# A change to a kernel

A Trainium2 kernel in Tile. Each change is traced through the code before it is run; then its result is given, and at the end why.

## The inputs

From the reference program:

~~~python
D_MODEL = 1024
BATCH = 1
SEQ = 256
DEPTH = 2
GRID_W = 64
CTX_LEN = 256
N_BRANCH = 3
BRANCH_W = 512
POOL_WINDOWS = (2, 4, 8, 16)
POOL_GROUPS = 4
POOL_GW = BRANCH_W // POOL_GROUPS
RWKV_HEADS = 8
RWKV_HD = BRANCH_W // RWKV_HEADS
DECAY_LORA = 32
ICLR_LORA = 32
GATE_LORA = 96
GN_EPS = 64e-5
NAT_HEADS = 8
NAT_HD = BRANCH_W // NAT_HEADS
NAT_KH_MAX = 8
NAT_KW = 16
NAT_SCALE = NAT_HD ** -0.5
D_FF = 2816
N_EXPERTS = 8
TOP_K = 2
N_DENSE = (DEPTH + 1) // 2
N_MOE = DEPTH // 2
RMS_EPS = 1e-6
IN_RWKV = 3 * BRANCH_W + 2 * DECAY_LORA + 2 * ICLR_LORA + GATE_LORA
OFF_RWKV = BRANCH_W
OFF_Q = OFF_RWKV + IN_RWKV
OFF_K = OFF_Q + BRANCH_W
OFF_V = OFF_K + BRANCH_W
OFF_GATE = OFF_V + BRANCH_W
IN_TOTAL = OFF_GATE + N_BRANCH * D_MODEL
kernel_name = 'hybrid_pool_rwkv7_nat_moe_dit'
~~~

The reference program's inputs, by name, type and shape:

~~~text
x: float32 [1, 256, 1024]
c: float32 [1, 1024]
ctx: float32 [1, 256, 1024]
c_ctx: float32 [1024]
w_mod: float32 [2, 1024, 6144]
b_mod: float32 [2, 6144]
norm_mix_g: float32 [2, 1024]
norm_ffn_g: float32 [2, 1024]
w_in: float32 [2, 1024, 6880]
pool_w: float32 [2, 4, 128, 128]
pool_scale: float32 [2, 512]
shift_mu: float32 [2, 2, 1760]
decay_w0: float32 [2, 2, 512]
decay_w2: float32 [2, 2, 32, 512]
iclr_a0: float32 [2, 2, 512]
iclr_a2: float32 [2, 2, 32, 512]
key_kk: float32 [2, 512]
key_ka: float32 [2, 512]
bonus_rk: float32 [2, 8, 64]
gn_g: float32 [2, 512]
gn_b: float32 [2, 512]
gate_g2: float32 [2, 96, 512]
nat_qn_g: float32 [2, 64]
nat_kn_g: float32 [2, 64]
nat_rpb: float32 [2, 8, 15, 31]
w_branch: float32 [2, 3, 512, 1024]
w_out: float32 [2, 1024, 1024]
ffn_w1: float32 [1, 1024, 2816]
ffn_w3: float32 [1, 1024, 2816]
ffn_w2: float32 [1, 2816, 1024]
router: float32 [1, 1024, 8]
moe_w1: float32 [1, 8, 1024, 2816]
moe_w3: float32 [1, 8, 1024, 2816]
moe_w2: float32 [1, 8, 2816, 1024]
~~~

## The kernel

This version passes the check below. Parts that the changes do not touch are left out, as marked.

~~~python
import math
from contextlib import ExitStack
import numpy as np
import concourse.bass as bass
import concourse.tile as tile
from concourse import mybir
from concourse._compat import with_exitstack
F32 = mybir.dt.float32
F32R = mybir.dt.float32r
I32 = mybir.dt.int32
AF = mybir.ActivationFunctionType
OP = mybir.AluOpType
AX = mybir.AxisListType
PSUM = bass.MemoryType.PSUM
DRAM = bass.MemoryType.DRAM
D = 1024
KD = 8
# ... lines 18 to 20 left out
KF = 22
NE = 8
FCH = [(0, 512), (512, 512), (1024, 512), (1536, 512), (2048, 512), (2560, 256)]
DECAY_C = math.exp(-0.5)
NEG = -1.0e30
V_PSC, V_MUP, V_MUN, V_W0, V_A0, V_KKK, V_KKA, V_BON, V_GNG, V_GNB, V_QN, V_KN, V_BMOD, V_NG = (
    0, 4, 18, 32, 40, 48, 52, 56, 60, 64, 68, 69, 70, 118)
V_N = 134
T_LO, T_GLO, T_K, T_R, T_V, T_Q, T_AK, T_AV, T_ZP, T_ZG = 0, 1, 2, 6, 10, 14, 18, 22, 26, 30
N_IN = 54
C_ID, C_MSK, C_I2, C_OB, C_ON, C_SEL, C_HC = 0, 128, 256, 320, 448, 576, 578
# ... lines 32 to 46 stand in the diff
        self.dbg = dbg or {}
        self.nlo = 0
        self.raw_bufs = None
        self.cpool = ctx.enter_context(tc.tile_pool(name="consts", bufs=1))
        self.dram = ctx.enter_context(tc.tile_pool(name="dr", bufs=1, space=DRAM))
        nc = self.nc
        cst = self.cpool.tile([128, C_N], F32, name="cst")
        nc.sync.dma_start(cst, I["cst"])
        self.cst = cst
        self.ident = cst[:, C_ID:C_ID + 128]
        self.mask = cst[:, C_MSK:C_MSK + 128]
        self.i2 = cst[:, C_I2:C_I2 + 64]
        self.ob = cst[:, C_OB:C_OB + 128]
        self.ones = cst[:, C_ON:C_ON + 128]
        hb = self.cpool.tile([8, 4, 128], F32R, name="hb")
        with tc.tile_pool(name="hb0", bufs=1) as hp:
            hb0 = hp.tile([8, 4, 128], F32, name="hb0")
            nc.sync.dma_start(hb0, I["heads"])
            nc.vector.tensor_copy(hb, hb0)
        self.hb = hb
        self.vec = []
        for l in range(2):
            v = self.cpool.tile([128, V_N], F32, name=f"vec{l}")
# ... lines 70 to 75 stand in the diff
    def psum(self, name, **banks):
        self.banks = banks
        self.ps = self.tc.tile_pool(name=f"ps{name}", bufs=1, space=PSUM, reuse_waits="tile")
        return self.ps
    def bank(self, tag, n):
        t = self.psp.tile([128, 512], F32, name=tag, tag=tag, bufs=self.banks[tag])
        return t[:, :n]
    def mm(self, n=512):
        return self.bank("mm", n)
    def sm(self, n=512):
        return self.bank("sm", n)
    def ch(self, n=512):
        return self.bank("ch", n)
    def u(self, n=512, dt=F32):
        t = (self.up if n == 512 else self.vp).tile([128, n], dt, name="u", tag=f"u{n}")
# ... lines 91 to 97 left out
    def split(self, hi, lo, src, hi_eng="act", lo_eng="dve"):
        nc = self.nc
        if hi_eng == "act":
            nc.scalar.copy(hi, src)
# ... lines 102 to 105 left out
    def wload(self, src, n, lo_eng=None, hi_eng="act"):
        raw = self.wp.tile([128, self.wn], F32, name="wraw", tag="wraw", bufs=self.raw_bufs)
        self.nc.sync.dma_start(raw[:, :n], src)
        hi = self.wp.tile([128, self.wn], F32R, name="whi", tag="whi")
        lo = self.wp.tile([128, self.wn], F32R, name="wlo", tag="wlo")
        if lo_eng is None:
# ... lines 112 to 115 left out
    def mm3(self, ps, parts):
        nc = self.nc
        n = len(parts)
        for i, (wh, wl, xh, xl) in enumerate(parts):
# ... lines 120 to 122 left out
    def rsqrt(self, src, n, scale, eps, floor=None):
        nc = self.nc
        x, y, t = (self.tiny.tile([128, n], F32, name="rs", tag="rs") for _ in range(3))
        if floor is None:
            nc.vector.tensor_scalar(x, src, scale, eps, op0=OP.mult, op1=OP.add)
# ... lines 128 to 130 left out
        nc.vector.tensor_scalar(y.bitcast(I32), t.bitcast(I32), -1.0, float(0x5F3759DF), op0=OP.mult, op1=OP.add)
        for _ in range(3):
            nc.vector.scalar_tensor_tensor(t, y, -0.5, y, op0=OP.mult, op1=OP.mult)
            nc.vector.tensor_tensor(t, t, x, op=OP.mult)
            nc.vector.scalar_tensor_tensor(y, t, 1.5, y, op0=OP.add, op1=OP.mult)
        return y
    def head_rsqrt(self, sq, n, scale, eps, floor=None):
        nc = self.nc
        nt = n // 128
        ss = self.sm(8 * nt)
        for c in range(4):
            for t in range(nt):
                nc.tensor.matmul(ss[:, 8 * t + 2 * c:8 * t + 2 * c + 2], sq[c][:, 128 * t:128 * t + 128],
                                 self.cst[:, C_HC:C_HC + 2], start=True, stop=True)
        y = self.rsqrt(ss, 8 * nt, scale, eps, floor)
        tp = self.sm(n)
        for t in range(nt):
            nc.tensor.transpose(tp[0:8, 128 * t:128 * t + 128], y[:, 8 * t:8 * t + 8], self.ident)
        hi, lo = (self.tiny.tile([8, 512], F32R, name="rh", tag="rh", bufs=4)[:, :n] for _ in range(2))
        self.split(hi, lo, tp[0:8, :], "act", "dve")
        return hi, lo
    def head_rows(self, rs, c, n):
        ps = self.sm(n)
# ... lines 154 to 166 left out
    def mod_part(self, l, j):
        nc = self.nc
        m = self.cpool.tile([128, KD, 2], F32, name=f"mod{l}_{j}")
        b = self.vec[l][:, V_BMOD + 8 * j:V_BMOD + 8 * j + 8]
        for half in range(2):
            ch = 2 * j + half
            ps = self.mm()
            for q in range(4):
                w = self.wp.tile([128, 2, 512], F32, name="wraw", tag="wraw", bufs=self.raw_bufs)
                nc.sync.dma_start(w, self.I["w_mod"][l, ch, :, 1024 * q:1024 * q + 1024])
                for kk in range(2):
                    g = 2 * (q % 2) + kk
                    nc.tensor.matmul(ps[32 * g:32 * g + 32, :], self.cs[:, 2 * q + kk, :], w[:, kk, :],
                                     start=q < 2, stop=q >= 2, tile_position=(0, 32 * g))
            row = self.scr()
            nc.scalar.copy(row, ps)
            pt = self.sm(8)
# ... lines 184 to 187 left out
            nc.vector.tensor_tensor(m[:, f0:f0 + 4], pt.rearrange("p (k i) -> p k i", i=2),
                                    b[:, f0:f0 + 4].unsqueeze(2).to_broadcast([128, 4, 2]), op=OP.add)
            yield 6.0
        if j in (1, 4):
            g = self.vec[l][:, V_NG + 8 * (j // 3):V_NG + 8 * (j // 3) + 8]
            nc.vector.tensor_scalar(m, m, 1.0, None, op0=OP.add)
            nc.vector.tensor_tensor(m, m, g.unsqueeze(2).to_broadcast([128, KD, 2]), op=OP.mult)
# ... lines 195 to 197 left out
    def norm_mod(self, x, l, which, lo, n, alloc, keep=False):
        nc = self.nc
        nt = n // 128
        ss = self.sm(KD * nt)
        for k in range(KD):
            sq = self.scr(n)
            nc.scalar.activation(sq, x[k], AF.Square)
            for t in range(nt):
                nc.tensor.matmul(ss[:, KD * t + k:KD * t + k + 1], sq[:, 128 * t:128 * t + 128], self.ones[:, 0:1],
                                 start=True, stop=True)
        s1 = self.tiny.tile([128, nt], F32, name="rs", tag="rs")
        nc.vector.tensor_reduce(s1, ss.rearrange("p (t k) -> p t k", k=KD), axis=AX.X, op=OP.add)
        r1 = self.rsqrt(s1, nt, 1.0 / D, 1e-6)
        dg = self.scr(n)
        rs = self.sm(n)
        for t in range(nt):
            s = slice(128 * t, 128 * t + 128)
# ... lines 215 to 217 left out
        res, full = [], []
        for k in range(KD):
            t = alloc(n, F32) if keep else self.scr(n)
            nc.vector.tensor_tensor(t, x[k], rs, op=OP.mult)
            for c0 in range(lo, lo + n, 256):
                i = 0 if c0 >= 256 else 1
                s = slice(c0 - lo, c0 - lo + 256)
                nc.vector.tensor_scalar(t[:, s], t[:, s], A[:, k, i:i + 1], B[:, k, i:i + 1],
                                        op0=OP.mult, op1=OP.add)
# ... lines 227 to 229 left out
            res.append((hi, lw))
            full.append(t)
        return (res, full) if keep else res
    def scr(self, n=512, dt=F32):
        t = self.sp.tile([128, n], dt, name="scr", tag="scr")
        return t
    def in_tile(self, l, j, full):
        hi, lo = self.wload(self.I["w_in"][l, j], 1024)
        n = 512 if full else 256
        ps = self.mm(n)
        s = slice(512 - n, 512)
# ... lines 241 to 243 left out
    def shifted(self, l, j, ps, pool, out=None):
        nc = self.nc
        v = self.vec[l]
        z = out if out is not None else pool(512, F32)
        nc.scalar.activation(z, ps, AF.Copy, scale=self.mu0[:, j:j + 1])
        z2, p2 = z.rearrange("p (s t) -> p s t", s=2), ps.rearrange("p (s t) -> p s t", s=2)
        nc.vector.scalar_tensor_tensor(z2[:, :, 1:], p2[:, :, :255], v[:, V_MUP + j:V_MUP + j + 1],
                                       z2[:, :, 1:], op0=OP.mult, op1=OP.add)
        nc.vector.scalar_tensor_tensor(z2[:, :, :255], p2[:, :, 1:], v[:, V_MUN + j:V_MUN + j + 1],
                                       z2[:, :, :255], op0=OP.mult, op1=OP.add)
# ... lines 254 to 261 left out
    def rwkv_front(self, l):
        nc, I, v = self.nc, self.I, self.vec[l]
        sv = self.sp_small
        self.mu0 = sv.tile([128, 14], F32, name="mu0")
        nc.vector.tensor_tensor(self.mu0, v[:, V_MUP:V_MUP + 14], v[:, V_MUN:V_MUN + 14], op=OP.add)
        nc.vector.tensor_scalar(self.mu0, self.mu0, -1.0, 1.0, op0=OP.mult, op1=OP.add)
        kah = sv.tile([128, 4], F32, name="kah")
        nc.vector.tensor_scalar(kah, v[:, V_KKA:V_KKA + 4], 0.5, None, op0=OP.mult)
        ka1 = sv.tile([128, 4], F32, name="ka1")
        nc.vector.tensor_scalar(ka1, kah, -1.0, 1.0, op0=OP.mult, op1=OP.add)
        hwa = sv.tile([128, 16], F32, name="hwa")
        nc.vector.tensor_scalar(hwa, v[:, V_W0:V_W0 + 16], 0.5, None, op0=OP.mult)
        lw = self.stp.tile([128, 512], F32, name="lw", bufs=1)
        scm = self.stp.tile([128, 512], F32, name="scm", bufs=1)
        nc.sync.dma_start(scm, I["starts"])
        nc.sync.dma_start(lw, I["lora"][l])
        self.g2 = sv.tile([96, 512], F32, name="g2")
        nc.sync.dma_start(self.g2, I["gate_g2"][l])
        self.gc = [sv.tile([128, 4, 8], F32, name=f"gc{d}") for d in range(2)]
        lo = self.shifted(l, 0, self.in_tile(l, T_LO, True), self.kz)
        nc.scalar.activation(lo[0:64, :], lo[0:64, :], AF.Tanh)
        yield 6.0
        def half_tanh(c, d, i):
            e, b = 64 * i + 32 * d, 8 * i + 4 * d + c
            ps = self.ch()
            nc.tensor.matmul(ps, lw[e:e + 32, 128 * c:128 * c + 128], lo[e:e + 32, :], start=True, stop=True,
                             tile_position=(e, 0))
# ... lines 289 to 292 left out
        for c in range(4):
            kc = self.shifted(l, 2 + c, self.in_tile(l, T_K + c, True), self.kz)
            kz.append(kc)
            kk = self.kz()
            nc.scalar.activation(kk, kc, AF.Square, scale=v[:, V_KKK + c:V_KKK + c + 1])
            kn.append(kk)
            yield 6.0
# ... lines 300 to 303 left out
        for c in range(4):
# ... lines 305 to 307 left out
            yield 6.0
            vc = self.shifted(l, 10 + c, self.in_tile(l, T_V + c, True), self.scr1)
            yield 6.0
            bz = []
            for d in range(2):
                st = self.stp.tile([128, 8, 5, 64], F32, name="st", tag="st")
                sw, sa = half_tanh(c, d, 0), half_tanh(c, d, 1)
                nc.gpsimd.tensor_scalar(sw, sw, 0.5, 0.5, op0=OP.mult, op1=OP.add)
                cs = self.scr1()
                nc.vector.tensor_tensor_scan(cs, scm, sw, 0.0, op0=OP.mult, op1=OP.add)
# ... lines 318 to 323 left out
                nc.vector.tensor_scalar(kd, sa, kah[:, c:c + 1], ka1[:, c:c + 1], op0=OP.mult, op1=OP.add)
                nc.vector.tensor_tensor(self.order(kd, 0), self.order(kd, 0), self.order(kc, d), op=OP.mult)
                s4 = lambda i, p=slice(0, 128): st[p, :, i, :].rearrange("p (s n) j -> p s n j", s=2)
                o4 = lambda a: self.c4(self.order(a, d))
                n4 = lambda a: self.c4(self.order(a, 0))
                H = (slice(0, 64), slice(64, 128))
                for p, i in zip(H, (2, 3)):
                    nc.vector.tensor_tensor(s4(i, p), n4(kd)[p], n4(iG)[p], op=OP.mult)
                nc.vector.scalar_tensor_tensor(iG, sa, 1.0, iG, op0=OP.add, op1=OP.mult)
                for p, i in zip(H, (3, 2)):
                    nc.vector.scalar_tensor_tensor(s4(i, p), n4(iG)[p], -0.5, o4(kk)[p], op0=OP.mult, op1=OP.mult)
                nc.vector.tensor_tensor(st[:, :, 1, 1:].rearrange("p (s n) j -> p s n j", s=2),
                                        n4(G)[:, :, :, :63], o4(kk)[:, :, :, 1:], op=OP.mult)
                nc.gpsimd.tensor_copy(st[:, :, 1, 0].rearrange("p (s n) -> p s n", s=2), o4(kk)[:, :, :, 0])
                nc.scalar.copy(s4(4), o4(vc))
                nc.gpsimd.tensor_tensor(s4(0), n4(G), o4(rc), op=OP.mult)
                nc.gpsimd.tensor_tensor(self.order(kd, 0), self.order(kd, 0), self.order(rc, d), op=OP.mult)
                bz.append(kd)
                lp = self.ch()
                l3 = lp.rearrange("p (n j) -> p n j", j=64)
                for n in range(8):
                    for hh, b in ((0, 3), (64, 2)):
                        nc.tensor.matmul(l3[hh:hh + 64, n, :], st[hh:hh + 64, n, b, :], st[hh:hh + 64, n, 1, :],
                                         start=True, stop=True, tile_position=(hh, hh))
                ls = self.scr1()
                nc.vector.tensor_tensor(ls.rearrange("p (n j) -> p n j", j=64), l3,
# ... lines 350 to 356 stand in the diff
            nc.vector.tensor_scalar(rkb, self.ob, v[:, V_BON + c:V_BON + c + 1], None, op0=OP.mult)
            nc.vector.tensor_tensor(self.order(bz[0], 0), self.order(bz[0], 0), self.order(bz[1], 1), op=OP.add)
            bp = self.ch()
            nc.tensor.matmul(bp, rkb, bz[0], start=True, stop=True)
            nc.vector.tensor_tensor(vc, bp, vc, op=OP.mult)
            nc.sync.dma_start(self.bonus[c], vc)
            yield 2.0
        glo = self.shifted(l, 1, self.in_tile(l, T_GLO, True), self.u)
        nc.scalar.activation(glo[0:96, :], glo[0:96, :], AF.Tanh, scale=0.5)
        nc.gpsimd.tensor_scalar(glo[0:96, :], glo[0:96, :], 0.5, 0.5, op0=OP.mult, op1=OP.add)
        self.glo = glo
        yield 6.0
    def kz(self, n=512, dt=F32):
        t = self.kzp.tile([128, n], dt, name="kz", tag="kz")
        return t
    def scr1(self, n=512, dt=F32):
        t = self.s1.tile([128, n], dt, name="s1", tag="s1")
# ... lines 374 to 413 stand in the diff
            c0 = 0 if need_o else 64
            for hh, p, q in H:
                g = self.ch()
                for c in range(4):
                    nc.tensor.matmul(g[:, 128 * c + c0:128 * c + 128],
                                     st[p, c, 2:4, :].rearrange("p a b -> p (a b)"),
                                     st[p, c, c0 // 64:2, :].rearrange("p a b -> p (a b)"),
                                     start=True, stop=True, tile_position=(p.start, 0))
                nc.vector.tensor_tensor(G[:, hh, :, c0:], g.rearrange("p (c x) -> p c x", c=4)[:, :, c0:],
                                        self.mask[:, c0:].unsqueeze(1).to_broadcast([128, 4, 128 - c0]), op=OP.mult)
            yield 2.0
            for hh, p, q in H:
                g = self.ch()
                idt = self.ident[p, p]
                for c in range(4):
                    nc.tensor.transpose(g[:, 64 * c:64 * c + 64], st[p, c, 2:4, :].rearrange("p a b -> p (a b)"), idt)
                for c in range(4):
                    nc.tensor.matmul(g[p, 256 + 64 * c:320 + 64 * c], st[p, c, 4, :], idt, start=True, stop=True,
                                     tile_position=(p.start, p.start))
                g4 = g.rearrange("p (x c j) -> p x c j", x=2, c=4)
                nc.scalar.copy(BK[:, hh], g4[:, 0])
                nc.scalar.copy(XV[p, hh], g4[p, 1])
            yield 2.0
            yp = self.ch(256)
            for c in range(4):
                for hh, p, q in H:
                    nc.tensor.matmul(yp[q, 64 * c:64 * c + 64], G[p, hh, c, 64:], XV[p, hh, c, :],
                                     start=True, stop=S is None, tile_position=(p.start, q.start))
                    if S is not None:
                        nc.tensor.matmul(yp[q, 64 * c:64 * c + 64], st[p, c, 1, :], S[p, c, :],
                                         start=False, stop=True, tile_position=(p.start, q.start))
            Y = pl.tile([128, 4, 64], F32, name="Y", tag="Y")
            nc.vector.tensor_copy(Y, yp.rearrange("p (c j) -> p c j", c=4))
            yield 2.0
            xp = self.ch(256)
            for c in range(4):
                for hh, p, q in H:
                    nc.tensor.matmul(xp[q, 64 * c:64 * c + 64], tt[q, c, :], Y[q, c, :],
                                     start=True, stop=True, tile_position=(q.start, q.start))
            x3 = xp.rearrange("p (c j) -> p c j", c=4)
            nc.vector.tensor_copy(XV[64:128, 0], x3[64:128])
            nc.scalar.copy(XV[0:64, 1], x3[0:64])
            yield 2.0
            if n < 7:
                sp = self.ch(256)
                for c in range(4):
                    for hh, p, q in H:
# ... lines 461 to 467 stand in the diff
                else:
                    nc.vector.tensor_tensor(nS, s3, S, op=OP.add)
                    nc.vector.tensor_tensor(nS, nS, gb, op=OP.mult)
            if need_o:
                op = self.ch(256)
                for c in range(4):
                    for hh, p, q in H:
                        if S is not None:
                            nc.tensor.matmul(op[p, 64 * c:64 * c + 64], S[p, c, :], st[p, c, 0, :],
                                             start=True, stop=False, tile_position=(p.start, p.start))
                        nc.tensor.matmul(op[p, 64 * c:64 * c + 64], XV[:, hh, c, :], G[:, hh, c, :64],
                                         start=S is None, stop=True, tile_position=(0, p.start))
# ... lines 480 to 489 stand in the diff
        nc, v = self.nc, self.vec[l]
        s = slice(512 - n, 512)
        sqs = []
        for c in range(4):
            w = self.wkv[c]
            mu = self.sm(n)
            nc.tensor.matmul(mu, self.ob, w, start=True, stop=True)
            nc.vector.scalar_tensor_tensor(w, mu, -1.0 / 64, w, op0=OP.mult, op1=OP.add)
            sq = self.ht(n)
            nc.scalar.activation(sq, w, AF.Square)
            sqs.append(sq)
        rs = self.head_rsqrt(sqs, n, 1.0 / 64, 64e-5)
        for c in range(4):
# ... lines 503 to 506 left out
            nc.vector.scalar_tensor_tensor(w, w, v[:, V_GNB + c:V_GNB + c + 1], bo, op0=OP.add, op1=OP.add)
            gp = self.sm(n)
            nc.tensor.matmul(gp, self.g2[:, 128 * c:128 * c + 128], self.glo[0:96, s], start=True, stop=True)
            nc.vector.tensor_tensor(w, w, gp, op=OP.mult)
    def head_norm(self, l, t0, full, gain, scale, eps):
        nc = self.nc
        n = 512 if full else 256
        ts, sqs = [], []
        for c in range(4):
            ps = self.in_tile(l, t0 + c, full)
# ... lines 517 to 520 left out
            ts.append(t)
            sqs.append(sq)
            yield 6.0 * n / 512
# ... lines 524 to 526 left out
        yield 3.0
        return ts
    def attention(self, l, c, full, qs, ks):
        nc, v = self.nc, self.vec[l]
        nq = 512 if full else 256
        q, k = qs[c], ks[c]
        vz = self.scr()
        nc.scalar.copy(vz, self.in_tile(l, T_AV + c, True))
        vp = self.sm()
        for t in range(4):
            nc.tensor.transpose(vp[:, 128 * t:128 * t + 128], vz[:, 128 * t:128 * t + 128], self.ident)
        vt = self.u()
        nc.vector.tensor_copy(vt, vp)
        yield 6.0
        out = self.u(nq)
        for lat in ((0, 1) if full else (1,)):
            nk = 512 if lat else 256
# ... lines 544 to 550 stand in the diff
                    nc.tensor.matmul(sp, q[p, q0 + 128 * qt:q0 + 128 * qt + 128], k[p, :nk], start=True, stop=True,
                                     tile_position=(64 * hh, 0))
                    if lat:
                        bt = self.ap_.tile([128, 256], F32, name="bt", tag="bt")
                        nc.sync.dma_start(bt, self.I["bias"][l, 2 * c + hh, qt])
                        nc.vector.tensor_tensor(sp[:, 256:], sp[:, 256:], bt, op=OP.add)
                    mx = self.ap_.tile([128, 2], F32, name="mx", tag="mx")
                    nc.vector.tensor_reduce(mx[:, 0:1], sp, axis=AX.X, op=OP.max, negate=True)
                    pr = self.scr(nk)
# ... lines 560 to 566 stand in the diff
                    for t in range(nk // 128):
                        nc.tensor.matmul(op[p, 128 * qt:128 * qt + 128], vt[:, 128 * t + 64 * hh:128 * t + 64 * hh + 64],
                                         pt[:, t], start=t == 0, stop=t == nk // 128 - 1, tile_position=(0, 64 * hh))
                nc.vector.tensor_copy(out[p, q0:q0 + 256], op[p, :])
                yield 5.0
        self.nat[c] = out
    def pool_branch(self, l, full):
        nc, v = self.nc, self.vec[l]
        n = 512 if full else 256
# ... lines 576 to 578 left out
        for g in range(4):
            ps = self.in_tile(l, T_ZP + g, full)
            win = 2 << g
            h = win // 2
            iv = self.pb.tile([128, 256], F32, name="iv", tag="iv", bufs=1)
            nc.sync.dma_start(iv, self.I["pinv"][g])
            t = self.scr(n)
            for i in range(ns):
                z = self.pb.tile([128, 272], F32, name="z", tag="z")
                nc.gpsimd.memset(z[:, 0:8], 0.0)
                nc.gpsimd.memset(z[:, 264:272], 0.0)
                nc.scalar.copy(z[:, 8:264], ps[:, 256 * i:256 * i + 256])
                cur, m, w = z, 272, 1
                while w < win:
                    nxt = self.pb.tile([128, 272], F32, name="z", tag="z")
                    nc.gpsimd.tensor_tensor(nxt[:, :m - w], cur[:, :m - w], cur[:, w:m], op=OP.add)
# ... lines 595 to 598 left out
            pp = self.sm(n)
# ... lines 600 to 603 left out
            yield 6.5
    def branch_split(self, tiles, n):
        res = []
        for t in tiles:
            hi = self.u(n, F32R)
            lo = self.u(n, F32R)
            self.split(hi, lo, t, "act", "pool")
            res.append((hi, lo))
        return res
    def gate_tile(self, l, b, f, full, pool):
        g = pool(512 if full else 256)
        self.nc.scalar.activation(g, self.in_tile(l, T_ZG + 8 * b + f, full), AF.Tanh, scale=0.5)
        return g
    def merge_branch(self, l, b, br, f, full, gate, acc):
        nc = self.nc
        n = 512 if full else 256
        hi, lo = self.wload(self.I["w_branch"][l, f, :, 512 * b:512 * b + 512], 512)
        ps = self.mm(n)
        self.mm3(ps, [(hi[:, 128 * k:128 * k + 128], lo[:, 128 * k:128 * k + 128], br[k][0], br[k][1])
                      for k in range(4)])
        nc.vector.scalar_tensor_tensor(gate, gate, 1.0, ps, op0=OP.add, op1=OP.mult)
        if acc is None:
            return gate
        nc.gpsimd.tensor_tensor(acc, acc, gate, op=OP.add)
        return acc
    def mixer(self, l, x, full, xnew, done=lambda: None):
        nc, tc = self.nc, self.tc
        n = 512 if full else 256
        self.tok0 = 512 - n
        self.nat, self.pool = [None] * 4, [None] * 4
# ... lines 634 to 640 stand in the diff
        self.sp_small = ex.enter_context(P("small", 1))
        self.tiny = ex.enter_context(P("tiny", 6))
        self.wp, self.wn, self.lo_mod, self.lo_pool = ex.enter_context(P("w", 2)), 1024, 2, 1
        self.raw_bufs = 2
        self.hp = ex.enter_context(P("h", 16))
        self.up = self.vp = ex.enter_context(P("u", self.n_u[l][0]))
        if not full:
            self.vp = ex.enter_context(P("v", self.n_u[l][1]))
        self.sp = ex.enter_context(P("scr", 4))
        with P("x", 8) as xp:
            xt = x(xp)
            self.h = self.norm_mod(xt, l, 0, 0, 512, self.ht)
            done()
        parts = iter(self.parts[l])
        def mods(k):
            for _ in range(k):
                for i in parts:
                    yield from self.mod_part(*i)
                    break
        def fill0():
# ... lines 661 to 677 stand in the diff
            for d in range(2):
                self.dump(f"ld{d}", self.ld[d])
                for c in range(4):
# ... lines 681 to 712 stand in the diff
        for c in range(4):
            self.dump(f"rw{c}", self.wkv[c])
            self.dump(f"nat{c}", self.nat[c])
            self.dump(f"pool{c}", self.pool[c])
        br = self.branch_split(self.wkv, n)
        m = []
        for f in range(8):
            a = self.merge_branch(l, 1, br, f, full, self.gate[f], self.acc[f])
# ... lines 721 to 723 left out
            m.append((hi, lo))
# ... lines 725 to 732 left out
        ex.close()
        return xt
    def residual(self, x, ps, g, n):
        for c0 in range(0, n, 256):
            i = 1 if n == 512 and c0 == 0 else 0
            s = slice(c0, c0 + 256)
            self.nc.vector.scalar_tensor_tensor(x[:, s], ps[:, s], g[:, i:i + 1], x[:, s], op0=OP.mult, op1=OP.add)
    def ffn(self, l, x):
        nc, tc = self.nc, self.tc
        with ExitStack() as ex:
            P = lambda name, bufs, **k: ex.enter_context(
                tc.tile_pool(name=f"{name}f{l}", bufs=bufs, reuse_waits="tile", **k))
            self.psp = ex.enter_context(self.psum(f"f{l}", mm=5, sm=3))
            self.tiny = P("tiny", 6)
            self.wp, self.wn, self.lo_mod, self.lo_pool = P("w", 4), 1024, 2, 1
            self.raw_bufs = 4
            self.sp = P("scr", 6)
            hp, up = P("h", 16), P("hid", 44)
# ... lines 751 to 753 left out
            for f in range(KF):
                pss = []
                for i in range(2):
# ... lines 757 to 760 left out
                    pss.append(ps)
# ... lines 762 to 767 left out
                hid.append((hi, lo))
            for f in range(KD):
                parts = []
                for k0 in range(0, KF, 8):
                    nk = min(8, KF - k0)
                    hi, lo = self.wload(self.I["ffn2"][f, :, 128 * k0:128 * (k0 + nk)], 128 * nk)
                    parts += [(hi[:, 128 * k:128 * k + 128], lo[:, 128 * k:128 * k + 128],
                               hid[k0 + k][0], hid[k0 + k][1]) for k in range(nk)]
# ... lines 776 to 778 left out
    def moe(self, l, x):
        nc, tc, I = self.nc, self.tc, self.I
        ident = self.ident
        with ExitStack() as ex:
            P = lambda name, bufs, **k: ex.enter_context(
                tc.tile_pool(name=f"{name}m", bufs=bufs, reuse_waits="tile", **k))
            self.psp = ex.enter_context(self.psum("e", mm=4, sm=4))
            self.tiny = P("tiny", 6)
            self.wp, self.wn, self.lo_mod, self.lo_pool = P("w", 6), 1024, 8, 0
            self.raw_bufs = 8
            one = P("one", 1)
            two = P("two", 2)
            ht = [[one.tile([128, D], F32R, name=f"ht{t}{i}") for i in range(2)] for t in range(2)]
            gate = [one.tile([128, NE], F32, name=f"gate{t}") for t in range(2)]
            msk = [one.tile([128, NE], F32, name=f"msk{t}") for t in range(2)]
            pos = [one.tile([128, NE], F32, name=f"pos{t}") for t in range(2)]
            acc = one.tile([128, KD, 256], F32, name="acc")
# ... lines 796 to 799 left out
            with ExitStack() as e2:
                Q = lambda name, bufs: e2.enter_context(tc.tile_pool(name=f"{name}m2", bufs=bufs, reuse_waits="tile"))
# ... lines 802 to 804 left out
                _, h = self.norm_mod(x, l, 1, 256, 256, al, keep=True)
                for t in range(2):
                    lg = self.sm(8)
# ... lines 808 to 813 left out
                    a, b = lgs.unsqueeze(1).to_broadcast([128, 8, 8]), lgs.unsqueeze(2).to_broadcast([128, 8, 8])
# ... lines 815 to 818 left out
                    nc.vector.tensor_tensor(c1, c1, c2, op=OP.add)
                    rank = two.tile([128, 8], F32, name="rank")
                    nc.vector.tensor_reduce(rank, c1, axis=AX.X, op=OP.add)
# ... lines 822 to 824 left out
                    nc.scalar.activation(gate[t], lgs, AF.Exp, bias=nm[:, 0:1])
                    nc.vector.tensor_tensor(gate[t], gate[t], msk[t], op=OP.mult)
                    nc.vector.tensor_reduce(nm[:, 1:2], gate[t], axis=AX.X, op=OP.add)
                    nc.vector.reciprocal(nm[:, 1:2], nm[:, 1:2])
                    nc.vector.tensor_scalar(gate[t], gate[t], nm[:, 1:2], None, op0=OP.mult)
                for t in range(2):
                    pp = self.sm(8)
# ... lines 832 to 835 left out
                for t in range(2):
                    for g in range(2):
                        tp = self.sm()
                        for k in range(4):
                            nc.tensor.transpose(tp[:, 128 * k:128 * k + 128],
                                                h[4 * g + k][:, 128 * t:128 * t + 128], ident)
                        s = slice(512 * g, 512 * g + 512)
                        nc.scalar.copy(ht[t][0][:, s], tp)
                        nc.vector.tensor_tensor(ht[t][1][:, s], tp, ht[t][0][:, s].bitcast(F32), op=OP.subtract)
            self.dump("gate0", gate[0])
            self.dump("gate1", gate[1])
            self.dump("pos1", pos[1])
            xep, hdp = P("xe", 1), P("hd", 7)
            nc.gpsimd.memset(acc, 0.0)
            cp = self.sm(8)
            for t in range(2):
                nc.tensor.matmul(cp, self.ones, msk[t], start=t == 0, stop=t == 1)
            most = one.tile([128, 1], F32, name="most")
            nc.vector.tensor_reduce(most, cp, axis=AX.X, op=OP.max)
            mosti = one.tile([128, 1], mybir.dt.int32, name="mosti")
            nc.vector.tensor_copy(mosti, most)
            self.experts(pos, msk, gate, ht, acc, two, xep, hdp)
            rv = nc.values_load(mosti[0:1, 0:1], min_val=0, max_val=256)
            with tc.If(rv > 128):
                for t in range(2):
                    nc.vector.tensor_scalar(pos[t], pos[t], -128.0, None, op0=OP.add)
                self.experts(pos, msk, gate, ht, acc, two, xep, hdp)
            self.dump("acc", acc)
            for f in range(KD):
                self.residual(x[f], acc[:, f], self.mod[l][5][:, f], 256)
    def experts(self, pos, msk, gate, ht, acc, two, xep, hdp):
        nxt = self.gather(0, pos, msk, gate, ht, two, xep)
        late = None
        for e in range(NE):
            cur = nxt
            hid = []
            for i, f in enumerate(FCH):
                self.hidden(e, f, cur, hid, two, hdp)
                if i == 1 and late:
                    self.scatter(*late, acc, xep)
            if e + 1 < NE:
                nxt = self.gather(e + 1, pos, msk, gate, ht, two, xep)
            late = (self.down(e, hid), cur)
        self.scatter(*late, acc, xep)
    def gather(self, e, pos, msk, gate, ht, two, xep):
# ... lines 881 to 883 left out
        stp = self.sm(256)
        gs = self.sm(2)
        for t in range(2):
            s = two.tile([128, 128], F32R, name="sel", tag="sel", bufs=4)
            nc.vector.tensor_scalar(s, iota, pos[t][:, e:e + 1], msk[t][:, e:e + 1], op0=OP.is_equal, op1=OP.mult)
            sel.append(s)
# ... lines 890 to 893 left out
        for t in range(2):
            nc.tensor.matmul(gs[:, 0:1], sel[t].bitcast(F32), gate[t][:, e:e + 1], start=t == 0, stop=t == 1)
# ... lines 896 to 907 left out
        for g in range(2):
            tp = self.sm()
            for k in range(4):
                nc.tensor.transpose(tp[:, 128 * k:128 * k + 128], xe[:, 512 * g + 128 * k:512 * g + 128 * k + 128], ident)
            t3 = tp.rearrange("p (k s) -> p k s", s=128)
# ... lines 913 to 915 left out
    def hidden(self, e, f, cur, hid, two, hdp):
        nc, I, ident = self.nc, self.I, self.ident
# ... lines 918 to 935 left out
        nk = fn // 128
        tp = self.sm(fn)
        for k in range(nk):
            nc.tensor.transpose(tp[:, 128 * k:128 * k + 128], a[:, 128 * k:128 * k + 128], ident)
        t3 = tp.rearrange("p (k s) -> p k s", s=128)
        hh = hdp.tile([128, 4, 128], F32R, name="hh", tag="hh")[:, :nk]
        hl = hdp.tile([128, 4, 128], F32R, name="hl", tag="hl")[:, :nk]
        nc.scalar.copy(hh, t3)
        nc.vector.tensor_tensor(hl, t3, hh.bitcast(F32), op=OP.subtract)
# ... lines 945 to 957 left out
    def scatter(self, ys, cur, acc, xep):
# ... lines 959 to 967 left out
        for f in range(0, KD, 2):
# ... lines 969 to 974 left out
            nc.vector.tensor_tensor(a, a, op, op=OP.add)
    def run(self, stop=None):
        nc, tc, I = self.nc, self.tc, self.I
# ... lines 978 to 981 left out
        with self.psum("0", mm=4, sm=4) as self.psp, tc.tile_pool(name="w0", bufs=4) as self.wp, \
                tc.tile_pool(name="scr0", bufs=2) as self.sp:
            self.raw_bufs = 4
            for i in [(0, 1), (0, 0)]:
                for _ in self.mod_part(*i):
                    pass
        def x0(pool):
            ts = []
            for k in range(KD):
                t = pool.tile([128, 512], F32, name="x0", tag="x0")
                nc.sync.dma_start(t, I["xT"][:, k])
                ts.append(t)
            return ts
        xs = self.dram.tile([KD, 128, 256], F32, name="xs")
        right = ExitStack()
        def keep():
            return x0(right.enter_context(tc.tile_pool(name="xr", bufs=8, side="right", reuse_waits="tile")))
        def x1(pool):
            return xt
        def x1_done():
            for k in range(KD):
                nc.sync.dma_start(xs[k], xt[k][:, 256:])
            right.close()
        def keep1():
            pool = self.ctx.enter_context(tc.tile_pool(name="xl", bufs=8, side="right", reuse_waits="tile"))
            ts = []
            for k in range(KD):
                t = pool.tile([128, 256], F32, name="xl", tag="xl")
                nc.sync.dma_start(t, xs[k])
                ts.append(t)
            return ts
        xt = self.mixer(0, x0, True, keep)
        if stop in ("front", "mix0"):
# ... lines 1015 to 1017 left out
            right.close()
            return
        self.ffn(0, xt)
        if stop == "ffn0":
            for k in range(KD):
                nc.sync.dma_start(self.out[k], xt[k][:, 256:])
            right.close()
# ... lines 1025 to 1031 left out
def backbone(ctx, tc, I, out, dbg=None, stop=None):
    Builder(ctx, tc, I, out, dbg).run(stop)
# ... lines 1034 to 1085 left out
def _layout(x, c, ctx, c_ctx, w_mod, b_mod, norm_mix_g, norm_ffn_g, w_in, pool_w, pool_scale, shift_mu, decay_w0,
# ... lines 1087 to 1095 left out
    A["xT"] = np.ascontiguousarray(np.concatenate([ctx[0], x[0]]).T.reshape(8, 128, 512).transpose(1, 0, 2))
# ... lines 1097 to 1143 left out
    for i, w in enumerate((moe_w1, moe_w3)):
# ... lines 1145 to 1148 left out
    A["moe13"] = m13
    A["moe2"] = np.ascontiguousarray(moe_w2[0].reshape(8, 22, 128, 1024).transpose(0, 2, 1, 3)).reshape(8, 128, 22528)
    return A
def kernel(**inputs):
    import concourse.bacc as _bacc
    from concourse.bass_utils import run_bass_kernel_spmd as _run
    nc = _bacc.Bacc("TRN2", target_bir_lowering=False, num_devices=1)
    arrays = _layout(**{k: np.asarray(v) for k, v in inputs.items()})
# ... lines 1157 to 1163 stand in the diff
    return np.ascontiguousarray(got.reshape(1024, 256).T).reshape(1, 256, 1024)
~~~

## The check

Each version is built for the chip and then run in the instruction-level simulator with its race detector on. The run must end, and the outputs must be finite and agree with the reference within bounds. A version can fail by a data race, a semaphore race, a deadlock, NaN or inf, wrong values, a read of memory that it has not written, or a refusal by the build. The simulator fills memory that was never written with NaN and refuses most reads of bytes that still belong to an earlier tile. Tile gives a tile its slot at its first write; tiles of one tag take their slots in the order in which the code first writes them, while other ready work may be reordered; a deadlock over slots is found when the kernel is built.

## Change 1, to the kernel above

~~~diff
--- before.py
+++ after.py
@@ -32,15 +32,23 @@
 C_N = 580
 R_TRI, R_IOTA, R_LT8 = 0, 128, 256
 R_N = 320
-def interleave(*gens):
-    live = [[0.0, i, g] for i, g in enumerate(gens)]
-    while live:
-        live.sort(key=lambda e: (e[0], e[1]))
-        e = live[0]
-        try:
-            e[0] += next(e[2])
-        except StopIteration:
-            live.pop(0)
+class Lanes:
+    def __init__(self, *gens):
+        self.now, self.live = 0.0, []
+        self.add(*gens)
+    def add(self, *gens):
+        n = len(self.live)
+        self.live += [[self.now, n + i, g] for i, g in enumerate(gens)]
+    def run(self, until=None):
+        while self.live:
+            e = min(self.live, key=lambda e: (e[0], e[1]))
+            self.now = e[0]
+            try:
+                e[0] += next(e[2])
+            except StopIteration:
+                self.live.remove(e)
+                if e[2] is until:
+                    return
 class Builder:
     def __init__(self, ctx, tc, I, out, dbg=None):
         self.ctx, self.tc, self.nc, self.I, self.out = ctx, tc, tc.nc, I, out
@@ -70,6 +78,14 @@
             nc.sync.dma_start(v, I["vec"][l])
             self.vec.append(v)
         self.mod = [[None] * 6 for _ in range(2)]
+    def first(self, gen, offset):
+        while True:
+            with self.tc.high_priority(offset):
+                try:
+                    t = next(gen)
+                except StopIteration:
+                    return
+            yield t
     def dump(self, name, ap):
         if name in self.dbg:
             self.nc.sync.dma_start(self.dbg[name], ap)
@@ -350,7 +366,7 @@
                                         self.mask[:, 64:128].unsqueeze(1).to_broadcast([128, 8, 64]), op=OP.mult)
                 nc.sync.dma_start(self.std[d][c], st.rearrange("p n x j -> p (n x j)"))
                 for hh in range(2):
-                    nc.sync.dma_start(self.ld[d][16 * c + 8 * hh:16 * c + 8 * hh + 8].rearrange("n s t -> s n t"),
+                    nc.sync.dma_start(self.ld[d][32 * hh + 8 * c:32 * hh + 8 * c + 8].rearrange("n s t -> s n t"),
                                       ls[64 * hh:64 * hh + 64].rearrange("p (n j) -> p n j", j=64))
                 yield 4.0
             rkb = self.scr1(128)
@@ -374,40 +390,69 @@
         return t
     def solve(self, d):
         nc = self.nc
-        L = [self.sv.tile([128, 32, 64 - 32 * i], F32, name=f"svL{i}", tag=f"svL{i}") for i in range(2)]
-        T = self.sv.tile([128, 32, 64], F32, name="svT", tag="svT")
-        for p in range(2):
-            for i in range(2):
-                nc.sync.dma_start(L[i][64 * p:64 * p + 64], self.ld[d][:, 32 * i:32 * i + 32, 32 * i:])
+        ld, td = self.ld[d], self.td[d]
+        U = self.sv.tile([128, 32, 32], F32, name="svU", tag="svU")
+        T = self.sv.tile([128, 32, 32], F32, name="svT", tag="svT")
+        for i in range(2):
+            b = slice(32 * i, 32 * i + 32)
+            nc.sync.dma_start(U[64 * i:64 * i + 64], ld[:, b, b])
+        V = self.V[d]
+        q0 = (64, 0)
         nc.gpsimd.memset(T, 0.0)
-        Tf = T.rearrange("p a b -> p (a b)")
-        nc.gpsimd.memset(Tf[0:64, 0:2048:66], 1.0)
-        nc.gpsimd.memset(Tf[64:128, 1:2048:66], 1.0)
+        nc.gpsimd.memset(T.rearrange("p a b -> p (a b)")[:, 0:1024:33], 1.0)
+        nc.gpsimd.memset(V, 0.0)
         yield 3.0
-        for s in range(63):
-            nj, nt = s // 2 + 1, 63 - s
-            tmp = self.sv.tile([128, 528], F32, name="svt", tag="svt")
+        for s in range(31):
+            nj, nt = s + 1, 31 - s
+            tmp = self.sv.tile([128, 256], F32, name="svt", tag="svt")
             t3 = tmp[:, :nj * nt].rearrange("p (a b) -> p a b", b=nt)
-            nc.vector.tensor_tensor(t3, L[s // 32][:, s % 32, s % 32 + 1:].unsqueeze(1).to_broadcast([128, nj, nt]),
+            nc.vector.tensor_tensor(t3, U[:, s, s + 1:].unsqueeze(1).to_broadcast([128, nj, nt]),
                                     T[:, :nj, s].unsqueeze(2).to_broadcast([128, nj, nt]), op=OP.mult)
             nc.vector.tensor_tensor(T[:, :nj, s + 1:], T[:, :nj, s + 1:], t3, op=OP.add)
             yield 0.15 + nj * nt * 2.1e-3
-        for p in range(2):
-            nc.sync.dma_start(self.td[d][:, :, p, :], T[64 * p:64 * p + 64])
-        yield 2.0
+        nc.vector.tensor_copy(U[0:64], T[0:64].rearrange("p a b -> p b a"))
+        for i in range(2):
+            nc.sync.dma_start(td[:, i], T[64 * i:64 * i + 64])
+        nc.sync.dma_start(td[:, 2], U[0:64])
+        M = self.sv.tile([128, 32, 32], F32, name="svM", tag="svU")
+        for hh in range(2):
+            q, h = q0[hh], slice(32 * hh, 32 * hh + 32)
+            nc.sync.dma_start(M[q:q + 32], ld[h, 0:32, 32:64].rearrange("n s t -> s n t"))
+            nc.sync.dma_start(V[q:q + 32, :, 32:], td[h, 2].rearrange("n s t -> s n t"))
+            for i in range(2):
+                nc.sync.dma_start(V[q + 32 * i:q + 32 * i + 32, :, 32 * i:32 * i + 32],
+                                  td[h, i].rearrange("n s t -> s n t"))
+        yield 4.0
+        for step in range(2):
+            for k0 in range(0, 32, 16):
+                ps = self.ch()
+                for k in range(16):
+                    for q in q0:
+                        o = 32 * k
+                        if step == 0:
+                            nc.tensor.matmul(ps[q + 32:q + 64, o:o + 32], M[q:q + 32, k0 + k, :], V[q:q + 32, k0 + k, 32:],
+                                             start=True, stop=True, tile_position=(q, q + 32))
+                        else:
+                            nc.tensor.matmul(ps[q:q + 32, o:o + 32], M[q + 32:q + 64, k0 + k, :],
+                                             V[q + 32:q + 64, k0 + k, 32:], start=True, stop=True,
+                                             tile_position=(q + 32, q))
+                p3 = ps.rearrange("p (k t) -> p k t", t=32)
+                for q, cp in zip(q0, (nc.vector.tensor_copy, nc.scalar.copy)):
+                    if step == 0:
+                        cp(M[q + 32:q + 64, k0:k0 + 16], p3[q + 32:q + 64])
+                    else:
+                        cp(V[q:q + 32, k0:k0 + 16, 32:], p3[q:q + 32])
+                yield 2.0
     def core(self, d, need_ctx):
         nc, pl = self.nc, self.p2
         H = ((0, slice(0, 64), slice(64, 128)), (1, slice(64, 128), slice(0, 64)))
         S = None
         for n in range(8):
             need_o = need_ctx or n >= 4
-            st = pl.tile([128, 4, 5, 64], F32, name="stg", tag="stg")
+            st = pl.tile([128, 4, 5, 64], F32, name="stg", tag="stg", bufs=3)
             nc.sync.dma_start(st.rearrange("p c x j -> p c (x j)"),
                               self.std[d].rearrange("c p (n x) -> p c n x", n=8)[:, :, n])
-            tt = pl.tile([128, 4, 64], F32, name="ttg", tag="ttg")
-            tv = self.td[d].rearrange("(c h n) a p t -> h n (a p) c t", h=2, n=8)
-            for hh, p, q in H:
-                nc.sync.dma_start(tt[q], tv[hh, n])
+            tt = self.V[d].rearrange("p (c n) t -> p n c t", n=8)[:, n]
             G = pl.tile([128, 2, 4, 128], F32, name="G", tag="G")
             BK = pl.tile([128, 2, 4, 64], F32, name="BK", tag="BK")
             XV = pl.tile([128, 2, 4, 64], F32, name="XV", tag="XV")
@@ -461,7 +506,7 @@
                         nc.tensor.matmul(sp[p, 64 * c:64 * c + 64], BK[:, hh, c, :], XV[:, hh, c, :],
                                          start=True, stop=True, tile_position=(0, p.start))
                 s3 = sp.rearrange("p (c j) -> p c j", c=4)
-                nS = pl.tile([128, 4, 64], F32, name="S", tag="S")
+                nS = pl.tile([128, 4, 64], F32, name="S", tag="S", bufs=4)
                 gb = self.gc[d][:, :, n].unsqueeze(2).to_broadcast([128, 4, 64])
                 if S is None:
                     nc.vector.tensor_tensor(nS, s3, gb, op=OP.mult)
@@ -480,10 +525,12 @@
                 o3 = op.rearrange("p (c j) -> p c j", c=4)
                 t0 = 256 * (n // 4) - self.tok0 + (64 * (n % 4) if d == 0 else 192 - 64 * (n % 4))
                 w = self.wk[:, :, t0:t0 + 64]
-                if d == 0:
+                if d == 1:
+                    o3 = o3[:, :, ::-1]
+                if n % 4 < 2:
                     nc.vector.tensor_copy(w, o3)
                 else:
-                    nc.vector.tensor_tensor(w, w, o3[:, :, ::-1], op=OP.add)
+                    nc.vector.tensor_tensor(w, w, o3, op=OP.add)
             S = nS
             yield 2.0
     def readout(self, l, n):
@@ -544,7 +591,7 @@
             q0 = (256 if lat else 0) if full else 0
             for hh in range(2):
                 p = slice(64 * hh, 64 * hh + 64)
-                op = self.sm(256)
+                op = self.ch(256)
                 for qt in range(2):
                     pt = self.ap_.tile([128, 4, 128], F32, name="pt", tag="pt", bufs=3)
                     sp = self.sm(nk)
@@ -560,7 +607,7 @@
                     nc.scalar.activation(pr, sp, AF.Exp, bias=mx[:, 0:1], accum_out=mx[:, 1:2])
                     nc.vector.reciprocal(mx[:, 1:2], mx[:, 1:2])
                     nc.vector.tensor_scalar(pr, pr, mx[:, 1:2], None, op0=OP.mult)
-                    tp = self.sm(nk)
+                    tp = self.ch(nk)
                     for t in range(nk // 128):
                         nc.tensor.transpose(tp[:, 128 * t:128 * t + 128], pr[:, 128 * t:128 * t + 128], self.ident)
                     nc.scalar.copy(pt[:, :nk // 128], tp.rearrange("p (t q) -> p t q", q=128))
@@ -634,7 +681,7 @@
         self.std = [self.dram.tile([4, 128, 2560], F32, name=f"std{l}{d}") for d in range(2)]
         self.bonus = [self.dram.tile([128, 512], F32, name=f"bon{l}{c}") for c in range(4)]
         self.ld = [self.dram.tile([64, 64, 64], F32, name=f"ld{l}{d}") for d in range(2)]
-        self.td = [self.dram.tile([64, 32, 2, 64], F32, name=f"td{l}{d}") for d in range(2)]
+        self.td = [self.dram.tile([64, 3, 32, 32], F32, name=f"td{l}{d}") for d in range(2)]
         ex = ExitStack()
         P = lambda name, bufs, **k: tc.tile_pool(name=f"{name}{l}", bufs=bufs, reuse_waits="tile", **k)
         self.psp = ex.enter_context(self.psum(f"m{l}", mm=3, sm=2, ch=3))
@@ -661,17 +708,12 @@
             self.qs = yield from self.head_norm(l, T_Q, full, self.vec[l][:, V_QN:V_QN + 1], 1.0, 64e-6)
             self.ks = yield from self.head_norm(l, T_AK, True, self.vec[l][:, V_KN:V_KN + 1], 1.0 / 64, 1e-6)
             yield from self.pool_branch(l, full)
-            self.acc = [None] * 8
-            br = self.branch_split(self.pool, n)
-            for f in range(8):
-                self.acc[f] = self.merge_branch(l, 0, br, f, full, self.gate_tile(l, 0, f, full, self.u), None)
-                yield 8.0 * n / 512
         with ExitStack() as ef:
             self.stp = ef.enter_context(P("st", 2))
             self.s1 = ef.enter_context(P("s1", 9))
             self.kzp = ef.enter_context(P("kz", 9))
             self.pb = ef.enter_context(P("pb", 4))
-            interleave(self.rwkv_front(l), fill0())
+            Lanes(self.first(self.rwkv_front(l), 100000), fill0()).run()
         if self.stop == "front":
             for c in range(4):
                 self.dump(f"bonus{c}", self.bonus[c])
@@ -681,32 +723,40 @@
                     self.dump(f"st{d}{c}", self.std[d][c])
             ex.close()
             return
-        er = ExitStack()
-        self.p2 = er.enter_context(P("p2", 2, side="right"))
         wkp = ex.enter_context(P("wk", 1))
         self.wk = wkp.tile([128, 4, n], F32, name="wk")
         self.wkv = [self.wk[:, c, :] for c in range(4)]
-        def fill1():
+        self.acc = [None] * 8
+        self.gate = [None] * 8
+        pb = self.branch_split(self.pool, n)
+        def fill_attention():
             for c in range(4):
                 yield from self.attention(l, c, full, self.qs, self.ks)
             br = self.branch_split(self.nat, n)
             for f in range(8):
                 self.acc[f] = self.merge_branch(l, 2, br, f, full, self.gate_tile(l, 2, f, full, self.u), self.acc[f])
                 yield 8.0 * n / 512
-            self.gate = []
+        def fill_pool():
             for f in range(8):
-                self.gate.append(self.gate_tile(l, 1, f, full, self.u))
+                self.acc[f] = self.merge_branch(l, 0, pb, f, full, self.gate_tile(l, 0, f, full, self.u), None)
+                yield 8.0 * n / 512
+            yield from mods(10)
+            for f in range(8):
+                self.gate[f] = self.gate_tile(l, 1, f, full, self.u)
                 yield 5.0 * n / 512
-        def rwkv0():
-            yield from self.solve(0)
-            yield from self.core(0, full)
-            yield from self.core(1, full)
-        def rwkv1():
-            yield 60.0
-            yield from self.solve(1)
-        with P("att", 2) as self.ap_, P("sv", 1) as self.sv:
-            interleave(rwkv0(), rwkv1(), fill1(), mods(10))
-        er.close()
+        def both(a, b):
+            for t, _ in zip(a, b):
+                yield t
+        vp = ex.enter_context(P("V", 1))
+        self.V = [vp.tile([128, 32, 64], F32, name=f"V{d}") for d in range(2)]
+        with P("att", 2) as self.ap_:
+            with P("sv", 2) as self.sv:
+                chain = both(self.solve(0), self.solve(1))
+                lanes = Lanes(chain, fill_attention(), fill_pool())
+                lanes.run(chain)
+            with P("p2", 2) as self.p2:
+                lanes.add(both(self.core(0, full), self.core(1, full)))
+                lanes.run()
         for c in range(4):
             self.dump(f"wkv{c}", self.wkv[c])
         self.readout(l, n)
@@ -1157,7 +1207,7 @@
     aps = {k: nc.dram_tensor(f"in_{k}", a.shape, mybir.dt.from_np(a.dtype), kind="ExternalInput").ap()
            for k, a in arrays.items()}
     out = nc.dram_tensor("out", (8, 128, 256), F32, kind="ExternalOutput").ap()
-    with tile.TileContext(nc) as tc:
+    with tile.TileContext(nc, schedule_with_timeline_sim=True) as tc:
         backbone(tc, aps, out)
     r = _run(nc, [{f"in_{k}": a for k, a in arrays.items()}], core_ids=[0])
     got = r.results[0]["out"]
~~~

### Trace

1. What each hunk alters.
 - `interleave` becomes `Lanes`, which can stop at one generator and accept more later.
 - `first` wraps each `next` in `tc.high_priority`.
 - The `ld` row index goes from `16*c+8*hh` to `32*hh+8*c`.
 - `solve` becomes two 32x32 inversions plus matmuls. Tags are svU, svT and svt, PSUM is `ch`, and the result stays in SBUF `V[d]`.
 - `core` gets stg with 3 bufs, `tt` as a view of V, and S with 4 bufs. Its output copies when `n % 4 < 2`.
 - `attention` moves `op` and `tp` from `sm` (2 banks) to `ch` (3 banks).
 - `td` becomes [64,3,32,32].
 - `mixer` moves the pool merge out of fill0, pairs the two cores, and opens sv and p2 one after the other.
 - `TileContext` gets a scheduling flag.

2. `Lanes`: `min` on (time, index), then `next`. A finished lane is removed, and `run(chain)` returns once chain ends. `lanes.add` starts the cores at `self.now`. `both` zips, so when a ends after its k-th yield, b has also made k yields. Both generators end on a yield with no code after it (`S = nS; yield 2.0`, and the final `yield 2.0` in `solve`). No tail is lost.

3. Is the system index consistent? `ld` row 32hh+8c+n holds `ls[64*hh + s, n, t]`. `solve` takes `h = 32*hh..+32` into partitions `q0[hh]`, 64 for hh=0 and 0 for hh=1. `core` has q = 64..127 for hh=0. `V.rearrange("p (c n) t -> p n c t", n=8)[:, n]` picks column 8c+n. These agree.

4. Algebra. The old recurrence gives T = (I-L)^-1, upper triangular, so T12 = T11·L12·T22.
 - U rows 0-63 hold block 0 of the 64 systems, rows 64-127 block 1.
 - `[:, 0:1024:33]` hits 32 diagonal entries.
 - Loop s=0: nj=1, nt=31. s=15: 16·16=256, exactly filling `tmp`. s=30: nj=31, nt=1.
 - U[0:64] becomes T11 transposed, and td[:,2] stores it. The DMA puts it in V's top-right block; T11 and T22 go on the diagonal.
 - Step 0 gives M[q:q+32].T @ T11^T = (T11·L12)^T, on partitions q+32..q+63.
 - Step 1 gives that transposed times T22 = T11·L12·T22, on q..q+31, copied to V's top right.
 The result is right. The lower-left block is zero from `nc.gpsimd.memset(V, 0.0)`.

5. Is anything in `solve` read unwritten? M[q:q+32] comes from a DMA, and M[q+32:q+64] from the step-0 copies for both k0 values (0 and 16) before step 1. PSUM reads name only the quadrants written: 1 and 3 in step 0, 0 and 2 in step 1. The 16 outputs of 32 columns fill 512 columns, one bank. V's top right is overwritten only in step 1, after every step-0 read of it in code; Tile orders that write after read. td and ld are Tile DRAM tiles, so the DMA round trip through td is ordered by completion waits.

6. Do row tiles q=64 and q=0 collide in one bank? Outputs are in different quadrants: (64,96) against (0,32), then (96,64) against (32,0). The Trainium skill states that an access to a different quadrant of one bank does not collide as measured, though it also carries a vendor warning about different row tiles in one bank. Its measured row-tile error is per bank and quadrant, and no quadrant here receives two row tiles. Each matmul has `start=True, stop=True`, so bit clearing has no open group to harm. The VectorE and ScalarE copies read different quadrants as well, and Tile serializes one bank across engines.

7. sv slots with 2 bufs, in lockstep: U0, U1, then M0 takes svU. U0's last accesses (its copy and `td[:, 2]` DMA) precede M0's first write; M1 likewise follows U1's. T has one per solve, and each svt dies within its own segment. No cycle.

8. `ch` with 3 banks: in `attention`, `op` gets its slot at its first matmul, after tp. No yield lies inside the qt loop, and op is copied out before `yield 5.0`; at most two are live. `solve` and `core` hold no `ch` tile over a yield. No starvation follows.

9. p2 slots. G, BK, XV and Y have one per core at n. Core 0's n+1 tile follows its own last use of n. stg 3: two live plus one ahead. S 4: during core 0's segment its S and nS and core 1's S are live, which is 3. These fit.

10. Output: n%4=0 writes block 0 (d=0) and block 3 (d=1); n%4=1 writes 1 and 2; n%4=2 adds to 2 and 1; n%4=3 adds to 3 and 0. With lockstep every add follows its copy in code. `need_o` starting at n=4 keeps this pattern.

11. u slots, the hard question. `n_u` is not printed, so old and new peaks are compared for layer 0, where n is 512.
 - Old: qs 4, ks 4, pool split 8, acc 8, which is 24, plus glo if the front ends before the last merge. The last branch split also reaches 8+8+8=24.
 - New: attention costs 6+4·5=26 per c, the pool merge 8 per f. At t=0: 4+4+1+8 = 17, plus vt and acc 1. At t=40 (c=1, f=5): qs 3, ks 3, vt 1, nat and out 2, glo 1, pb 8, acc 6 = 24. At t=56 (c=2, f=7): 2+2+1+2+1+8+8 = 24.
 This does not exceed 24. The pool merges end at 64, before attention's merge at 104, so `self.acc[f]` is set. In layer 1 these are 32 and 64, and u256 peaks near 20 in that phase.

12. Could gates overlap the nat split? With no mods left, split 8, acc 8, gate 8, glo and one temporary give 26, above 24. But `mods(10)` stands first and costs 12 per part. With six parts gates start at 136 and nat merges end at 168, about 23. `self.parts` is left out, so this stays open as a risk.

13. Space per partition: sv 2·(4096+4096+1024)=18432; p2 15360+8192+4096+4096+2048+4096=37888; V 16384. Peak V+p2 is 54272, against the old sv 22592 plus p2 32768 = 55360. wk and att are unchanged. After the cores V remains beside xr, 16384+16384, below that peak.

14. `high_priority` around the front can move its work earlier, but tiles of one tag still get first writes in code order. The earliest unscheduled instruction therefore finds the slot state of a sequential run. Whether the new context names exist in the builder is not shown.

15. Weighing: no certain fault was found. The riskiest new access is `core` reading V through `tt`; `V[q:q+32, k0:k0+16, 32:]` closes its last gap, with Tile's dependency from the copy. The remaining doubt is u-slot count against `n_u` and `parts` (deadlock at build). The forecast is a pass.

Verdict before the run: it passes the check (chance of passing: 77 in 100).

### Result

The version passed the check.

## Why change 1 passed

A near version deadlocked:

~~~text
DeadlockException: Deadlock detected!
Tile S_3661 (needed by I-3662, InstTensorTensor from kernel.py::517) is waiting for a slot of tag 'S' (without tag= or offset=, a tile's tag is its name) of pool 'p20' (bufs=2); all of that tag's slots are held by S_3283, S_3304.
Tile stg_4036 (needed by I-4037, InstDMACopy from kernel.py::456) is waiting for a slot of tag 'stg' (without tag= or offset=, a tile's tag is its name) of pool 'p20' (bufs=2); all of that tag's slots are held by stg_3712, stg_3729.
[cut]
~~~

From that version to this one (the hunks that bear on the fault; 5 others are left out):

~~~diff
--- before.py
+++ after.py
@@ -453,5 +450,5 @@
         for n in range(8):
             need_o = need_ctx or n >= 4
-            st = pl.tile([128, 4, 5, 64], F32, name="stg", tag="stg")
+            st = pl.tile([128, 4, 5, 64], F32, name="stg", tag="stg", bufs=3)
             nc.sync.dma_start(st.rearrange("p c x j -> p c (x j)"),
                               self.std[d].rearrange("c p (n x) -> p c n x", n=8)[:, :, n])
@@ -510,5 +507,5 @@
                                          start=True, stop=True, tile_position=(0, p.start))
                 s3 = sp.rearrange("p (c j) -> p c j", c=4)
-                nS = pl.tile([128, 4, 64], F32, name="S", tag="S")
+                nS = pl.tile([128, 4, 64], F32, name="S", tag="S", bufs=4)
                 gb = self.gc[d][:, :, n].unsqueeze(2).to_broadcast([128, 4, 64])
                 if S is None:
~~~

The place most easily broken is the slot count of `S` once `both(self.core(0, full), self.core(1, full))` puts two cores in lockstep over one pool.

After n=0 each core holds one `S`. At n=1 core 0 runs `nc.vector.tensor_tensor(nS, s3, S, op=OP.add)`: it reads its own old `S` while writing the new one, so that old tile cannot be released first. Core 1's old `S` waits for core 1's own add, whose `nS` is first written later under the same tag. Three slots are the minimum; `tag="S", bufs=4` gives them with one spare.

The near version left `S` at the pool's 2. Its message fits: `S_3661`, needed by `I-3662` (a tensor-tensor), waits while `S_3283` and `S_3304` hold both slots, likely the two cores' n=0 states. The wait on `stg_4036` is likely a consequence: its holders `stg_3712` and `stg_3729` are numbered after `S_3661`, so they belong to work behind the blocked add. `bufs=3` on `stg` alone would not free an `S` slot (not run).

The deciding rule is that a tile needs its slot at its first write, and an instruction that still reads the old tile while first writing the new one cannot use the old one's slot; the slot at first write comes from the stated Tile rules, and the message confirms the held slots.

The trace in hindsight. The forecast was right. Step 9 decided it: "its S and nS and core 1's S are live, which is 3" recounts correctly against four slots, though briefly, and without the add that reads old `S` while writing `nS`. Step 15 instead named the V read as riskiest; the near version broke at `S`.

Recounted: step 4's 16·16=256, step 13's 18432, 37888, 54272 and 55360, and step 11's 24 at t=40 and t=56.

Steps 11 and 12 rested on unprinted `n_u` and `parts`, and step 14 on unseen builder names; the clean build settles that slots and names sufficed here. The run does not settle for the chip step 6's two row tiles in one bank, different quadrants.

To carry over. When two recurrences that were sequential are put in lockstep over one pool, count for each carried tag every lane's old tile plus the new one being written, and check whether the writing instruction also reads the old tile.
